# A change to a kernel

A Trainium2 kernel in raw Bass. Each change is traced through the code before it is run; then its result is given, and at the end why.

## The inputs

From the reference program:

~~~python
D_MODEL = 1024
BATCH = 1
SEQ = 512
DEPTH = 2
DEC_BATCH = 8
DEC_SEQ = 4
PAST_LEN = 4096
PAGE_SIZE = 128
GDN_HEADS = 4
GDN_DK = 128
GDN_DV = 128
GLA_HEADS = 4
GLA_DK = 64
GLA_DV = 128
GLA_GATE_RANK = 16
GLA_GATE_NORMALIZER = 16.0
SSD_HEADS = 8
SSD_HEADDIM = 64
SSD_GROUPS = 2
SSD_DSTATE = 128
CONV_WIDTH = 4
CHUNK = 64
D_FF = 2816
N_BRANCHES = 3
NORM_EPS = 1e-6
GDN_QK = GDN_HEADS * GDN_DK
GDN_V = GDN_HEADS * GDN_DV
GDN_CONV_DIM = 2 * GDN_QK + GDN_V
GLA_QK = GLA_HEADS * GLA_DK
GLA_V = GLA_HEADS * GLA_DV
SSD_INNER = SSD_HEADS * SSD_HEADDIM
SSD_BC = SSD_GROUPS * SSD_DSTATE
SSD_CONV_DIM = SSD_INNER + 2 * SSD_BC
IN_SIZES = (GDN_CONV_DIM, GDN_V, GDN_HEADS, GDN_HEADS,
            GLA_QK, GLA_QK, GLA_V, GLA_V, GLA_GATE_RANK,
            SSD_INNER, SSD_CONV_DIM, SSD_HEADS,
            N_BRANCHES * D_MODEL)
D_IN = sum(IN_SIZES)
kernel_name = 'hybrid_gdn_gla_ssd_macaron_step'
~~~

The reference program's inputs, by name, type and shape:

~~~text
x_prompt: float32 [1, 512, 1024]
x_sample: float32 [8, 4, 1024]
state_gdn_conv: float32 [2, 8, 3, 1536]
state_gdn: float32 [2, 8, 4, 128, 128]
state_gla: float32 [2, 8, 4, 64, 128]
state_ssd_conv: float32 [2, 8, 3, 1024]
state_ssd: float32 [2, 8, 8, 64, 128]
ffn1_norm_pre: float32 [2, 1024]
ffn1_norm_post: float32 [2, 1024]
ffn1_w_gate: float32 [2, 1024, 2816]
ffn1_w_up: float32 [2, 1024, 2816]
ffn1_w_down: float32 [2, 2816, 1024]
mix_norm_pre: float32 [2, 1024]
mix_norm_post: float32 [2, 1024]
w_in: float32 [2, 1024, 8224]
b_merge: float32 [2, 3, 1024]
gdn_conv_w: float32 [2, 1536, 4]
gdn_A_log: float32 [2, 4]
gdn_dt_bias: float32 [2, 4]
gdn_norm: float32 [2, 128]
gla_gate_up: float32 [2, 16, 256]
gla_gate_bias: float32 [2, 256]
gla_norm: float32 [2, 128]
ssd_conv_w: float32 [2, 1024, 4]
ssd_conv_b: float32 [2, 1024]
ssd_A_log: float32 [2, 8]
ssd_dt_bias: float32 [2, 8]
ssd_D: float32 [2, 8]
ssd_norm: float32 [2, 512]
w_br_gdn: float32 [2, 512, 1024]
w_br_gla: float32 [2, 512, 1024]
w_br_ssd: float32 [2, 512, 1024]
w_out: float32 [2, 1024, 1024]
ffn2_norm_pre: float32 [2, 1024]
ffn2_norm_post: float32 [2, 1024]
ffn2_w_gate: float32 [2, 1024, 2816]
ffn2_w_up: float32 [2, 1024, 2816]
ffn2_w_down: float32 [2, 2816, 1024]
~~~

## The kernel

This version passes the check below. Parts that the changes do not touch are left out, as marked.

~~~python
from contextlib import ExitStack
from itertools import product as product_of
import concourse.bass as bass
import numpy as np
from concourse import mybir
P = 128
D_MODEL, DEPTH, D_FF = 1024, 2, 2816
SEQ, DEC_BATCH, DEC_SEQ = 512, 8, 4
SAMPLE = DEC_BATCH * DEC_SEQ
T = SEQ + SAMPLE
HALF = T // 2
KD = D_MODEL // P
KF = D_FF // P
EPS = 1e-6
C = 128
CHUNKS = SEQ // C
STEPS = CHUNKS + 1
HEADS = 4
# ... lines 19 to 22 left out
LEVELS, SAMPLE_LEVELS = 7, 2
# ... lines 24 to 28 left out
CONV_TILES = 20
ROW_A, ROW_B, ROW_DT, ROW_R = 0, 32, 64, 96
(F1PRE, F1POST, MPRE, MPOST, F2PRE, F2POST) = range(0, 48, 8)
BMERGE, CONVW, CONVB = 48, 72, 152
GDNN, GLAN, SSDN, SSDD = 172, 173, 174, 178
SBIAS, ALOG, SIGN = 182, 183, 184
GLAB, GUP, NPRM = 192, 448, 704
IDENT, TRI, REV, MASK = 0, 128, 256, 384
ONES = MASK + LEVELS * 128
# ... lines 38 to 43 stand in the diff
B_FFN1, B_PROJ = 0, FFN_BLOCKS
B_MERGE = B_PROJ + 4 + 40
B_OUT = B_MERGE + 6 * KD
B_FFN2 = B_OUT + KD
BLOCKS = B_FFN2 + FFN_BLOCKS
RAW, SPLIT = 4, 2
# ... lines 50 to 53 left out
MULT, ADD, SUB, MIN, MAX = ALU.mult, ALU.add, ALU.subtract, ALU.min, ALU.max
# ... lines 55 to 58 left out
class Step:
    def __init__(self, layer, n, states, levels, cols, c):
        self.c = c
        self.layer, self.n, self.states, self.levels = layer, n, states, levels
        self.cols = cols
        self.prompt = states == 1
        self.once = layer * STEPS + c
# ... lines 66 to 71 stand in the diff
    return Step(layer, C, 1, LEVELS, bass.ds(c * C, C), c)
def sample_step(layer):
    return Step(layer, SAMPLE, DEC_BATCH, SAMPLE_LEVELS, slice(SEQ, T), CHUNKS)
ORDER = "clclcllggllgslggslgsglgslgslgslglglglgggg"
SAMPLE_ORDER = "clclcl" + "gsl" * 10 + "glgg"
# ... lines 77 to 84 left out
def trunk(nc, io):
    ctx = ExitStack()
    with ctx:
        base = -(-nc.sbuf_base // 64) * 64
        def at(name, offset, shape, dt=F32):
            return nc.alloc_sbuf_tensor_at(name, shape, dt, offset=base + offset)
        def sem(name):
            return ctx.enter_context(nc.semaphore(name))
        TB = T * 4
# ... lines 94 to 100 left out
        RING = place[0]
# ... lines 102 to 104 left out
        cst = put("cst", [P, NCONST])
# ... lines 106 to 113 left out
        R = place[0]
        assert base + R + 68 * TB <= nc.sbuf_usable_end, (base + R + 68 * TB, nc.sbuf_usable_end)
        def row(name, r, shape, dt=F32, more=0):
            return at(name, R + r * TB + more, shape, dt)
        hh, hl = row("hh", 0, [P, KD, T], F32R), row("hl", 8, [P, KD, T], F32R)
        ah, al = row("ah", 16, [P, KF, T], F32R), row("al", 38, [P, KF, T], F32R)
# ... lines 120 to 128 left out
        cs_in = row("cs_in", 65, [P, CONV_TILES, DEC_BATCH, 3])
        cs_p = row("cs_p", 66, [P, CONV_TILES, 3])
        cs_s = row("cs_s", 66, [P, CONV_TILES, DEC_BATCH, 3], more=256)
        assert 4 * 4 * PADW <= 5 * TB and 2 * 4 * PADW <= 3 * TB
        sp, se, sl = (row(s, 16 + SX + i, [P, T]) for i, s in enumerate(("sp", "se", "sl")))
        cm = at("cm", RSTD_POST, [P, T])
# ... lines 135 to 140 stand in the diff
            work(f"g{i}", i) for i in range(17))
        kqg = at("kqg", R + 2048 * 2, [P, 2, 512])
# ... lines 143 to 148 stand in the diff
        dtt, xsc = (at(s, R + 59 * TB + 1088 + 64 * i, [P, 2, 8]) for i, s in enumerate(("dtt", "xsc")))
        bx = at("bx", RING + 13312, [P, 512])
        kd_b, u_b = proj[:, SB:SB + 2, 0:512], proj[:, SC:SC + 2, 0:512]
        gla_places = dict(
            {n: at(f"t_{n}", RING + 17408 + 1024 * i, [P, 256]) for i, n in enumerate("gk a".split())},
            vt=at("t_vt", RING + 26624, [P, 512]),
# ... lines 155 to 158 left out
            att=at("t_att", RING + 30976, [P, HEADS * SAMPLE]),
            rc=at("t_rc", R + 58 * TB, [P, SAMPLE]), vc=at("t_vc", R + 58 * TB + 128, [P, 4 * SAMPLE]),
            z=at("t_z", R + 58 * TB + 1024, [P, 256]))
        F0, W0 = R + 60 * TB, RING + 24576
        gla_prompt = dict(
            dl=at("l_dl", F0, [P, LEVELS, 256]),
# ... lines 165 to 171 stand in the diff
            **{n: at(f"s_{n}", RING + 16384 + 2048 * i, [P, 512]) for i, n in enumerate("xd xe s bt".split())})
        ssd_places = dict(
            {n: at(f"u_{n}", RING + 1024 * i, [P, 256]) for i, n in enumerate("xbc ea dd ce".split())},
            yo=at("u_yo", RING + 4096, [P, 4 * SAMPLE]), xd=at("u_xd", RING + 5120, [P, 512]),
            bb=at("u_bb", RING + 7168, [P, 512]), xb=at("u_xb", RING + 9216, [P, 2, 512]),
            skq=at("u_skq", RING + 13312, [P, 2, 512]), bw=at("u_bw", RING + 15360, [P, 512]))
# ... lines 178 to 187 left out
        ps = ctx.enter_context(nc.psum_tensor("ps", [P, 8, 512], F32))
        ident, tri, rev = (cst[:, a:a + P] for a in (IDENT, TRI, REV))
# ... lines 190 to 202 left out
        def group(b, rows=DEC_SEQ):
# ... lines 204 to 208 left out
        started = sem("started")
        loaded = sem("loaded")
        prm_in = sem("prm_in")
        raw_full = [sem(f"raw_full{i}") for i in range(RAW)]
        hi_done, lo_done = sem("hi_done"), sem("lo_done")
        blk_done = sem("blk_done")
        sq_ready, sum_ready, ln_ready, rstd_ready = (sem(s) for s in ("sq_ready", "sum_ready", "ln_ready", "rstd_ready"))
        x_tmp, x_done = sem("x_tmp"), sem("x_done")
        hf_ready, hh_ready, hl_ready = sem("hf_ready"), sem("hh_ready"), sem("hl_ready")
        sil_done, prod_done = sem("sil_done"), sem("prod_done")
        ah_done, al_done = sem("ah_done"), sem("al_done")
        out_done = sem("out_done")
# ... lines 221 to 231 stand in the diff
            "bc d dx sa st tr ea ce att xd xe bt y yo yc su sm s mp skc wide").split()}
        zeroed = sem("zeroed")
        st_in = [sem(f"st_in{b}") for b in range(3)]
        st_prompt, st_out = sem("st_prompt"), sem("st_out")
        n_ = {s: sem("o_" + s) for s in ("yz", "sq", "ss", "ln", "rs", "t", "tz", "hi", "lo")}
        sg_done, mac_tmp, mac_done, mh_done, ml_done, bm_ready = (
            sem(s) for s in ("sg_done", "mac_tmp", "mac_done", "mh_done", "ml_done", "bm_ready"))
        saved = sem("saved")
        def value(eng, v):
            eng.compute_val(v)
            eng.wait_ge(started, 1)
            return v
        def further(eng, v):
            eng.compute_val(v)
            eng.wait_ge(loaded, 32)
            return v
        block = ctx.enter_context(nc.Block())
        @block.sync
        def _(sp_):
            sp_.dma_start(cst[:], io["cst"]).then_inc(loaded, 16)
            sp_.dma_start(x[:], io["x"].rearrange("p (k t) -> p k t", k=KD)).then_inc(loaded, 16)
            def blocks(layer, first, i, nks, source):
                for j, nk in enumerate(nks):
                    sp_.wait_ge(lo_done, value(sp_, layer * BLOCKS + i * len(nks) + (first + j + 1)))
                    sp_.dma_start(raw[:, j % RAW, 0:nk, :], source(j)).then_inc(raw_full[j % RAW], 16)
# ... lines 257 to 261 left out
                           lambda j: tiles("up", layer * (2 * UPS) + i * 4 + (which * UPS + j)))
# ... lines 263 to 267 left out
            def save_prompt_states(layer):
                for name, cols, live in (("gdn", 512, gs), ("gla", 256, ls), ("ssd", 512, ss_)):
                    sp_.dma_start(io["out_p_" + name][bass.ds(layer, 1)].rearrange("a p n -> (a p) n"), live[:, 0:cols]).then_inc(st_prompt, 16)
# ... lines 271 to 274 left out
            def load_states(layer):
                for b in range(3):
                    sp_.wait_ge((g_, l_, s_)[b]["s"], value(sp_, layer * STEPS + (CHUNKS + 1)))
                for b, (outside, inside) in enumerate(sample_states("in_", layer)):
                    sp_.dma_start(inside, outside).then_inc(st_in[b], 16)
            def save_states(layer):
                for b, (outside, inside) in enumerate(sample_states("out_s_", layer)):
                    sp_.wait_ge((g_, l_, s_)[b]["s"], value(sp_, layer * STEPS + (STEPS + 1)))
# ... lines 283 to 288 stand in the diff
            with sp_.Fori(0, DEPTH) as layer:
                sp_.wait_ge(x_done, value(sp_, layer * (3 * KD) + 1))
                sp_.dma_start(prm[:], io["prm"][bass.ds(layer, 1)].rearrange("a p n -> (a p) n")).then_inc(prm_in, 16)
                ffn(layer, 0, B_FFN1)
                blocks(layer, B_PROJ, 0, (2,) * 4,
# ... lines 294 to 300 left out
                sp_.wait_ge(st_prompt, value(sp_, layer * 48 + 48))
# ... lines 302 to 306 left out
            sp_.wait_ge(x_done, DEPTH * 3 * KD + 1)
            sp_.dma_start(io["y"].rearrange("p (k t) -> p k t", k=KD), x[:]).then_inc(saved, 16)
            sp_.wait_ge(saved, 16)
            sp_.wait_ge(cs_saved, DEPTH * 32)
            sp_.wait_ge(st_prompt, DEPTH * 48)
            sp_.wait_ge(st_out, DEPTH * 48)
        @block.gpsimd
        def _(pool):
            def blocks(layer, first, i, nks):
                for j, nk in enumerate(nks):
# ... lines 317 to 324 left out
                    pool.tensor_tensor(lo, src, hi.bitcast(F32), SUB).then_inc(lo_done, 1)
# ... lines 326 to 341 left out
        def _(pe):
# ... lines 343 to 402 left out
            def ffn(layer, which, first):
                pre_stats(layer, 4 * which)
                def up(i):
# ... lines 406 to 418 left out
            def common(step):
# ... lines 420 to 422 left out
                pe.wait_ge(both["cc"], value(pe, step.once + 1))
                pe.transpose(ps[0:n, 2, 0:P], cc[:, 0:n], ident).then_inc(both["tmp"], 1)
                yield
                pe.wait_ge(both["tm"], value(pe, step.once + 1))
                pe.matmul(ps[0:n, 3, 0:P], tri_n[0:n, 0:n], tm[0:n, :], start=True, stop=True)
                pe.matmul(ps[0:n, 3, P:2 * P], rev_n[0:n, 0:n], tm[0:n, :], start=True, stop=True)
                pe.matmul(ps[:, 3, 2 * P:2 * P + n], tm[0:n, :], tri_n[0:n, 0:n], start=True, stop=True).then_inc(both["cum"], 1)
                pe.wait_ge(g_["sq"], value(pe, step.once + 1))
# ... lines 431 to 440 left out
            def gdn(step):
# ... lines 442 to 455 left out
                last.then_inc(g_["kk"], 1)
                pe.wait_ge(g_["d"], value(pe, o + 1))
                for h in range(HEADS):
                    last = pe.transpose(ps[0:n, 2, h * P:(h + 1) * P], kn[:, h * n:(h + 1) * n], ident)
                last.then_inc(g_["kt"], 1)
                yield
                yield
                def through_state(bank, h, src):
# ... lines 464 to 493 stand in the diff
                            last = pe.transpose(ps[0:n, 3, h * P:(h + 1) * P], rt[:, h * n:(h + 1) * n], ident)
                        last.then_inc(g_["rtt"], 1)
# ... lines 496 to 516 stand in the diff
                pe.wait_ge(g_["u"], value(pe, o + 1))
                for h in range(HEADS):
                    last = pe.matmul(ps[:, 2, h * n:(h + 1) * n], uu[0:n, h * P:(h + 1) * P],
                                     att[0:n, h * n:(h + 1) * n], start=False, stop=True, skip_group_check=True)
                last.then_inc(g_["o"], 1)
                for h in range(HEADS):
                    last = pe.matmul(ps[:, 3, h * P:(h + 1) * P], kd[0:n, h * P:(h + 1) * P],
                                     uu[0:n, h * P:(h + 1) * P], start=True, stop=True)
                last.then_inc(g_["su"], 1)
                yield
            def gdn_sample(step):
                n, o = step.n, step.once
                pe.wait_ge(g_["bx"], value(pe, step.layer + 1))
                pe.wait_ge(both["rg"], further(pe, o + 1))
                pe.matmul(ps[:, 2, 0:2 * HEADS * n], ones, bx[:, 0:2 * HEADS * n], start=True, stop=True).then_inc(g_["bc"], 1)
# ... lines 532 to 537 left out
                last.then_inc(g_["kk"], 1)
# ... lines 539 to 545 left out
                last.then_inc(g_["mp"], 1)
                yield
                yield
                pe.wait_ge(g_["x"], value(pe, step.level + 1))
                pe.wait_ge(g_["ma"], further(pe, step.layer * 4 + 1))
# ... lines 551 to 553 left out
                last.then_inc(g_["xtt"], 1)
                pe.wait_ge(st_in[0], value(pe, step.layer * 16 + 16))
                pe.wait_ge(g_["kg"], further(pe, o + 1))
                pe.wait_ge(g_["atb"], further(pe, o + 1))
                for i, h in product_of(range(2), range(HEADS)):
                    for b in range(4 * i, 4 * i + 4):
                        last = pe.matmul(ps[group(b, 8), 2 + i, h * P:(h + 1) * P], kqs[:, h * 64 + b * 8:h * 64 + b * 8 + 8],
# ... lines 561 to 567 stand in the diff
                    last = pe.matmul(ps[0:n, 0, c], al_[0:n, c], xx[0:n, c], start=True, stop=True)
                last.then_inc(g_["p"], 1)
                yield
                pe.wait_ge(g_["pc"], value(pe, step.solve + 1))
                for h in range(HEADS):
# ... lines 573 to 575 left out
                pe.wait_ge(g_["ma"], value(pe, step.layer * 4 + 2))
# ... lines 577 to 580 left out
                last.then_inc(g_["mp"], 1)
                yield
                pe.wait_ge(g_["rt"], value(pe, o + 1))
                for h in range(HEADS):
                    last = pe.transpose(ps[0:n, 0, h * P:(h + 1) * P], rt[:, h * n:(h + 1) * n], ident)
                last.then_inc(g_["rtt"], 1)
                pe.wait_ge(g_["ma"], value(pe, step.layer * 4 + 3))
                for i in range(2):
                    for h in range(HEADS):
                        last = pe.transpose(ps[:, 2 + i, h * P:(h + 1) * P], kd_b[:, i, h * P:(h + 1) * P], ident)
# ... lines 591 to 597 stand in the diff
                last.then_inc(g_["up"], 1)
                pe.wait_ge(g_["kd"], value(pe, o + 1))
                for i, h in product_of(range(2), range(HEADS)):
                    for b in range(4 * i, 4 * i + 4):
                        last = pe.matmul(ps[group(b), 2 * i, h * P:(h + 1) * P],
                                         xt[0:n, h * n + DEC_SEQ * b:h * n + DEC_SEQ * (b + 1)],
                                         rr[0:n, h * P:(h + 1) * P], start=True, stop=True)
                last.then_inc(g_["mp"], 1)
# ... lines 606 to 612 left out
                for i, h in product_of(range(2), range(HEADS)):
                    for b in range(4 * i, 4 * i + 4):
                        if h == 0 and b == 0:
                            pe.wait_ge(g_["ma"], value(pe, step.layer * 4 + 4))
                        elif h == 0 and b == 3:
                            pe.wait_ge(g_["oc"], value(pe, o + 2))
                        elif h == 0 and b >= 4:
                            pe.wait_ge(g_["sa"], value(pe, step.layer * 7 + b - 3))
                        last = pe.matmul(ps[:, b % 4, h * P:(h + 1) * P], kd_b[group(b), i, h * P:(h + 1) * P],
                                         u_b[group(b), i, h * P:(h + 1) * P], start=True, stop=True)
                        if h == HEADS - 1:
                            last.then_inc(g_["su"], 1)
# ... lines 625 to 627 left out
            def gla(step):
                n, o = step.n, step.once
                L = gla_prompt
                pe.wait_ge(l_["rc"], value(pe, o + 1))
# ... lines 632 to 652 left out
                pe.wait_ge(l_["cp"], further(pe, step.score + step.levels + 1))
# ... lines 654 to 929 left out
        def _(act):
# ... lines 931 to 967 left out
            def view(a, k, n):
                return a[:, 0:k * n].rearrange("p (k t) -> p k t", k=k)
            def common(step):
                n, o = step.n, step.once
                act.wait_ge(g_["oc"], value(act, o + 1))
                act.activation(view(sq8, 8, n), proj[:, GQ:GQ + 8, step.cols], ACT.Square).then_inc(g_["sq"], 1)
                act.wait_ge(both["tmp"], value(act, o + 1))
                act.activation(tm[0:n, :], ps[0:n, 2, 0:P], ACT.Copy).then_inc(both["tm"], 1)
# ... lines 976 to 990 left out
                act.activation(rs8[:, 0:8 * n], rs8[:, 0:8 * n], ACT.Exp, scale=-0.5).then_inc(g_["rs"], 1)
                yield
            def gdn(step):
                n, o = step.n, step.once
                act.wait_ge(g_["bc"], value(act, o + 1))
                act.activation(eg[:, 0:4 * n], ps[:, 2, 0:4 * n], ACT.Exp).then_inc(g_["eg"], 1)
                yield
                act.wait_ge(g_["d"], value(act, o + 1))
                act.activation(dd[0:n, 0:4 * n], dd[0:n, 0:4 * n], ACT.Exp).then_inc(g_["dx"], 1)
# ... lines 1000 to 1013 stand in the diff
                act.activation(uu[0:n, :], ps[0:n, 1, :], ACT.Copy).then_inc(g_["u"], 1)
                act.wait_ge(g_["o"], value(act, o + 1))
                act.activation(proj[:, GV:GV + 4, step.cols], view(ps[:, 2, :], 4, n), ACT.Copy).then_inc(g_["oc"], 1)
                yield
            def gdn_sample(step):
                n, o = step.n, step.once
                def decay(*of):
                    for b in of:
# ... lines 1022 to 1024 left out
                        last.then_inc(g_["sm"], 1)
# ... lines 1026 to 1029 left out
                act.activation(dd[0:n, 0:4 * n], dd[0:n, 0:4 * n], ACT.Exp).then_inc(g_["dx"], 1)
                yield
                act.wait_ge(g_["mp"], value(act, step.layer * 3 + 1))
                column = ps[:, 1, 0:160].rearrange("p (i c) -> p i c", i=2)
                act.activation(rgt[:, :, :], column[:, :, 0:72], ACT.Exp)
                act.activation(dtt[:, :, :], column[:, :, 72:80], ACT.Copy).then_inc(g_["ma"], 1)
                yield
                act.wait_ge(g_["xtt"], value(act, o + 1))
                act.activation(xx[0:n, 0:4 * n], ps[0:n, 1, 0:4 * n], ACT.Copy).then_inc(g_["xi"], 1)
                yield
                act.wait_ge(g_["p"], value(act, step.solve + 1))
                act.activation(pp[0:n, 0:4 * n], ps[0:n, 0, 0:4 * n], ACT.Copy).then_inc(g_["pc"], 1)
                act.wait_ge(g_["sk"], value(act, o + 1))
                act.activation(g_skq[:, :].rearrange("p (i c) -> p i c", i=2), ps[:, 2:4, :], ACT.Copy).then_inc(g_["ma"], 1)
                yield
                decay(0, 1)
                act.wait_ge(g_["rt"], value(act, o + 1))
                act.activation(batches(qo[:, :], HEADS), by_batch_of(2, HEADS, 1), ACT.Copy).then_inc(g_["ma"], 1)
                yield
                act.wait_ge(g_["rtt"], value(act, o + 1))
                act.activation(rr[0:n, :], ps[0:n, 0, :], ACT.Copy).then_inc(g_["r"], 1)
                decay(2, 3)
                yield
                act.wait_ge(g_["up"], value(act, o + 1))
                act.activation(uu[0:n, :], ps[0:n, 1, :], ACT.Copy).then_inc(g_["u"], 1)
                act.wait_ge(g_["mp"], value(act, step.layer * 3 + 3))
                act.activation(u_b, ps[:, 0:3:2, :], ACT.Copy).then_inc(g_["ma"], 1)
# ... lines 1057 to 1061 left out
            def log_sigmoid(step, L):
                n, o = step.n, step.once
                act.wait_ge(l_["zt"], value(act, o + 1))
                for a, (func, scale, bias) in enumerate(((ACT.Abs, 1.0, 0.0), (ACT.Exp, -1.0, 0.0), (ACT.Ln, 1.0, 1.0))):
                    if a:
                        act.wait_ge(l_["a"], value(act, step.layer * (3 * STEPS) + 3 * step.c + a))
                    act.activation(L["a"][0:n, :], L["a" if a else "z"][0:n, :], func, scale=scale, bias=bias).then_inc(l_["a"], 1)
# ... lines 1069 to 1190 left out
            def branch_norms(layer):
# ... lines 1192 to 1209 left out
                def high(number, b):
# ... lines 1211 to 1310 left out
        def _(dve):
# ... lines 1312 to 1319 left out
            def scale(k, wcol):
                return dve.scalar_tensor_tensor(out=hf[:, k, :], in0=x[:, k, :], scalar=prm[:, wcol + k:wcol + k + 1],
                                                in1=rstd[:, :], op0=MULT, op1=MULT)
            def low(layer, number, k):
# ... lines 1324 to 1403 left out
            def view(a, k):
                return a.rearrange("p (k t) -> p k t", k=k)
            def over(a, k):
                n, m = a.shape
                return a.rearrange("p (k t) -> p k t", k=1).to_broadcast([n, k, m])
            def each(a, m):
                n, k = a.shape
                return a.rearrange("p (k t) -> p k t", t=1).to_broadcast([n, k, m])
            def causal_of(step):
                return cst[:, CAUSAL:CAUSAL + P] if step.prompt else cst[0:SAMPLE, CAUSAL_S:CAUSAL_S + SAMPLE]
            def common(step):
                n, o = step.n, step.once
                dve.wait_ge(g_["oc"], value(dve, o + 1))
# ... lines 1417 to 1425 left out
                if not step.prompt:
                    dve.wait_ge(g_["brb"], value(dve, o + 1))
                    dve.tensor_tensor(view(bx[:, 0:16 * n], 16), over(br[:, 0:n], 16), each(cst[:, ROWS:ROWS + 16], n), MULT).then_inc(g_["bx"], 1)
                yield
            def keys_and_decays(step, spread_a):
# ... lines 1431 to 1434 left out
                dve.scalar_tensor_tensor(out=view(qn[:, 0:w], 4), in0=proj[:, GQ:GQ + 4, step.cols], scalar=GDN_SCALE,
                                         in1=view(rs8[:, 0:w], 4), op0=MULT, op1=MULT).then_inc(g_["qk"], 1)
# ... lines 1437 to 1444 left out
            def level(step, l):
                n, w = step.n, HEADS * step.n
                m = cst[0:n, MASK + l * P:MASK + l * P + n]
                return dve.tensor_tensor(view(al_[0:n, 0:w], 4), view(aa[0:n, 0:w], 4), over(m, 4), MULT)
            def first_levels(step, kk, kq, spread_b):
                n, o = step.n, step.once
                w = HEADS * n
                dve.wait_ge(g_["kk"], value(dve, o + 1))
                dve.wait_ge(g_["dx"], further(dve, o + 1))
                dve.tensor_tensor(aa[0:n, 0:w], kk, dd[0:n, 0:w], MULT)
                dve.tensor_tensor(att[0:n, 0:w], kq, dd[0:n, 0:w], MULT).then_inc(g_["at"], 1)
                dve.wait_ge(g_["at"], value(dve, o + 1))
# ... lines 1457 to 1466 stand in the diff
                keys_and_decays(step, ps[:, 2, :])
                yield
                dve.wait_ge(g_["qk"], value(dve, o + 1))
                dve.tensor_tensor(kg[:, 0:w], kn[:, 0:w], eg[:, 0:w], MULT)
                dve.tensor_tensor(qg[:, 0:w], qn[:, 0:w], eg[:, 0:w], MULT).then_inc(g_["kg"], 1)
# ... lines 1472 to 1501 stand in the diff
                    last = dve.scalar_tensor_tensor(out=s, in0=s, scalar=eg[:, h * n + n - 1:h * n + n],
                                                    in1=ps[:, 3, h * P:(h + 1) * P], op0=MULT, op1=ADD)
                last.then_inc(g_["s"], 1)
                yield
            def gdn_sample(step):
# ... lines 1507 to 1516 left out
                last.then_inc(g_["kg"], 1)
# ... lines 1518 to 1522 left out
                dve.wait_ge(g_["q"], value(dve, step.solve + 1))
                dve.wait_ge(g_["x"], further(dve, step.level + 1))
                dve.tensor_tensor(xt[0:n, 0:w], xt[0:n, 0:w], ps[0:n, 1, w:2 * w], SUB).then_inc(g_["x"], 1)
                dve.wait_ge(g_["x"], value(dve, step.level + 2))
                dve.tensor_tensor(view(xt[0:n, 0:w], 4), view(xt[0:n, 0:w], 4), each(tm[0:n, ROW_B:ROW_B + 4], n), MULT).then_inc(g_["tb"], 1)
                dve.wait_ge(g_["mp"], value(dve, step.layer * 3 + 2))
                dve.tensor_tensor(batches(rt[:, 0:w], HEADS), proj[:, GV:GV + 4, step.cols].rearrange("p h (b t) -> p h b t", t=DEC_SEQ),
                                  by_batch_of(2, HEADS, 0), SUB).then_inc(g_["rt"], 1)
# ... lines 1531 to 1538 left out
                dve.wait_ge(g_["ma"], further(dve, step.layer * 4 + 3))
                dve.tensor_tensor(proj[:, GV:GV + 4, step.cols], view(qo[:, :], 4), view(ps[:, 3, 0:w], 4), ADD).then_inc(g_["oc"], 1)
                yield
                for b in range(DEC_BATCH):
                    dve.wait_ge(g_["su"], value(dve, step.update + b + 1))
                    dve.wait_ge(g_["sm"], further(dve, step.layer * DEC_BATCH + b + 1))
                    s = states[:, b, :]
                    dve.tensor_tensor(s, s, ps[:, b % 4, :], ADD).then_inc(g_["s" if b == DEC_BATCH - 1 else "sa"], 1)
                    if b % 2:
                        yield
            def gate_inputs(step, L):
                n, o = step.n, step.once
                w = 2 * n
                dve.wait_ge(l_["oc"], value(dve, o + 1))
# ... lines 1553 to 1555 left out
                dve.tensor_copy(L["rc"][96:128, 0:n], proj[96:128, SMALL, step.cols]).then_inc(l_["rc"], 1)
                dve.tensor_copy(view(L["vc"][:, 0:4 * n], 4), proj[:, LV:LV + 4, step.cols]).then_inc(l_["vc"], 1)
# ... lines 1558 to 1561 left out
                dve.tensor_copy(view(L["ks"][:, 0:w], 2), proj[:, LK:LK + 2, step.cols]).then_inc(l_["qk"], 1)
# ... lines 1563 to 1672 left out
                    last = dve.scalar_tensor_tensor(out=S["dd"][0:n, h * n:(h + 1) * n], in0=spread_dt(h),
                                                    scalar=gc[0:n, ROW_DT + h:ROW_DT + h + 1], in1=causal_of(step),
                                                    op0=SUB, op1=MIN)
# ... lines 1676 to 1697 left out
                    last = dve.tensor_tensor(view(S["dd"][0:n, c], 4), view(S["dd"][0:n, c], 4), over(ps[0:n, 7, g * n:(g + 1) * n], 4), MULT)
# ... lines 1699 to 1732 left out
                    last = dve.tensor_tensor(view(S["dd"][0:n, c], 4), view(S["dd"][0:n, c], 4), over(ps[0:n, 7, g * n:(g + 1) * n], 4), MULT)
# ... lines 1734 to 1745 left out
                dve.tensor_tensor(S["xb"][:, :, :].rearrange("p i (h m) -> p i h m", m=64),
                                  ps[:, 6:8, :].rearrange("p i (h m) -> p i h m", m=64),
                                  xsc[:, :, :].rearrange("p i (h m) -> p i h m", m=1).to_broadcast([P, 2, SSD_HEADS, 64]),
                                  MULT).then_inc(s_["xe"], 1)
# ... lines 1750 to 1848 left out
def pack(a):
# ... lines 1850 to 1897 left out
    cst = np.zeros((P, NCONST), np.float32)
# ... lines 1899 to 1909 left out
    cst[:n, REV_S:REV_S + n] = same & (j > i)[:n, :n]
    for at_, r in enumerate((*range(ROW_A, ROW_A + 4), *range(ROW_B, ROW_B + 4), *range(ROW_DT, ROW_DT + 8))):
        cst[r, ROWS + at_] = 1.0
    cst[:, EPSC] = EPS
    cst[:, CAUSAL:CAUSAL + P] = np.where(i >= j, 0.0, BARRED)
# ... lines 1915 to 1920 stand in the diff
    out["in_gdn"] = a["state_gdn"].transpose(0, 3, 1, 2, 4).reshape(DEPTH, P, DEC_BATCH, 512)
    gla = a["state_gla"].reshape(DEPTH, DEC_BATCH, 2, 2, 64, P)
    out["in_gla"] = gla.transpose(0, 3, 4, 1, 2, 5).reshape(DEPTH, P, DEC_BATCH, 256)
    out["in_ssd"] = a["state_ssd"].transpose(0, 4, 1, 2, 3).reshape(DEPTH, P, DEC_BATCH, 512)
    return {k: np.ascontiguousarray(v) for k, v in out.items()}
# ... lines 1926 to 1940 left out
    return tuple(np.ascontiguousarray(o) for o in outs)
def kernel(**inputs):
# ... lines 1943 to 1946 left out
    io = {k: nc.dram_tensor("in_" + k, v.shape, mybir.dt.from_np(v.dtype), kind="ExternalInput").ap() for k, v in arrays.items()}
    for k, shape in OUTS.items():
        io[k] = nc.dram_tensor("res_" + k, shape, F32, kind="ExternalOutput").ap()
# ... lines 1950 to 1952 left out
~~~

## The check

Each version is built for the chip and then run in the instruction-level simulator with its race detector on. The run must end, and the outputs must be finite and agree with the reference within bounds. A version can fail by a data race, a semaphore race, a deadlock, NaN or inf, wrong values, a read of memory that it has not written, or a refusal by the build. The simulator fills memory that was never written with NaN and refuses most reads of bytes that still belong to an earlier tile.

## Change 1, to the kernel above

~~~diff
--- before.py
+++ after.py
@@ -38,6 +38,8 @@
 TRI_S, REV_S, ROWS, EPSC, EPSROW = ONES + 128, ONES + 160, ONES + 192, ONES + 208, ONES + 209
 CAUSAL, CAUSAL_S = ONES + 212, ONES + 340
 NCONST = ONES + 372
+B = 64
+BLOCK_LEVELS = 6
 BARRED = -30000.0
 UPS, DOWNS = 2 * KF, 3 * KD
 FFN_BLOCKS = UPS + DOWNS
@@ -66,6 +68,7 @@
         self.solve = layer * SOLVES + c * (LEVELS - 1)
         self.inner = (layer * CHUNKS + c) * (LEVELS - 2)
         self.level = layer * (CHUNKS * LEVELS + SAMPLE_LEVELS) + c * LEVELS
+        self.block = layer * (CHUNKS * BLOCK_LEVELS + SAMPLE_LEVELS) + c * BLOCK_LEVELS
         self.score = layer * SCORES + c * (LEVELS + 1)
         self.update = layer * (CHUNKS + DEC_BATCH) + c
 def prompt_step(layer, c):
@@ -135,6 +138,7 @@
         cc, tm, gc = (row(s, 57, [P, P], more=512 * i) for i, s in enumerate(("cc", "tm", "gc")))
         br, rg = (row(s, 59, [P, P], more=512 * i) for i, s in enumerate(("br", "rg")))
         states = row("states", 60, [P, DEC_BATCH, 512])
+        blk = row("blk", 57, [P, BLOCK_LEVELS + 1, B], more=2048)
         def work(name, k, units=1, dt=F32):
             return at(name, R + 2048 * k, [P, 512 * units], dt)
         (kn, qn, _, _, eg, dd, aa, att, al_, xx, xt, pp, rt, rr, uu, kd, gs) = (
@@ -143,6 +147,11 @@
         kg, qg = kqg[:, 0, :], kqg[:, 1, :]
         kqs = at("kqs", R + 2048 * 2, [P, 2 * HEADS * SAMPLE])
         sq8, rs8 = work("sq8", 0, 2), work("rs8", 5, 2)
+        def half_slots(names, k):
+            return (at(s, R + 2048 * k + 1024 * i, [P, HEADS * B]) for i, s in enumerate(names))
+        al2 = tuple(half_slots(("al_even", "al_odd"), 8))
+        (xb, aab), (xtb, xo), (ppb, aax) = (half_slots(s, 9 + i) for i, s in enumerate(
+            (("xb", "aab"), ("xtb", "xo"), ("ppb", "aax"))))
         g_skq = work("g_skq", 13, 2)
         qo = at("g_qo", R + 2048 * 12 + 1024, [P, P])
         rgt = at("rgt", R + 59 * TB + 512, [P, 2, 72])
@@ -165,7 +174,7 @@
             **{n: at(f"l_{n}", F0 + 7168 + 2048 * i, [P, 512]) for i, n in enumerate(("att", "vc", "vt"))},
             **{n: at(f"l_{n}", F0 + 13312 + 1024 * i, [P, 256]) for i, n in enumerate("z a gk bt".split())},
             **{n: at(f"l_{n}", W0 + 1024 * i, [P, 256]) for i, n in enumerate("eb er qs qe kd ks kt s".split())},
-            rc=at("l_rc", R + 58 * TB, [P, P]))
+            rc=at("l_rc", R + 57 * TB + 1536, [P, P]))
         ls = gla_prompt["s"]
         ssd_prompt = dict(
             {n: at(f"s_{n}", RING + 4096 * i, [P, 1024]) for i, n in enumerate("xbc ea dd ce".split())},
@@ -221,11 +230,12 @@
         evict_done, small_done = sem("evict_done"), sem("small_done")
         pad_zero, tap, conv_done, csil_done = (sem(s) for s in ("pad_zero", "tap", "conv_done", "csil_done"))
         cs_loaded, cs_saved, cw_ready = sem("cs_loaded"), sem("cs_saved"), sem("cw_ready")
+        blk_in = sem("blk_in")
         narrow = {s: sem("n_" + s) for s in ("act", "dve")}
         both = {s: sem("r_" + s) for s in "cc tmp tm cum rg br".split()}
         g_ = {s: sem("g_" + s) for s in (
             "xx qx xtt bc d dx brb sq ss ln rs qk kk kt eg kg at atb xi kd al p pc q x "
-            "tb sk rt rtt r up u o oc su sm s bx mp ma sa").split()}
+            "tb cx sk rt rtt r up u o oc su sm s bx mp ma sa").split()}
         l_ = {s: sem("l_" + s) for s in (
             "rc z zt a g1 gk b bt qk qe dl d1 d2 ml at cp vc vtp vt kdp kt o oc su sm s mp ma sa").split()}
         s_ = {s: sem("s_" + s) for s in (
@@ -283,6 +293,8 @@
                     sp_.dma_start(outside, inside).then_inc(st_out, 16)
             def save_conv(layer):
                 sp_.wait_ge(conv_done, value(sp_, layer * CONV_TILES + CONV_TILES))
+                sp_.wait_ge(csil_done, value(sp_, layer * CONV_TILES + CONV_TILES + 2))
+                sp_.dma_start(blk[:, :, :], io["blk"].rearrange("p (l c) -> p l c", c=B)).then_inc(blk_in, 16)
                 sp_.dma_start(io["out_p_conv"][bass.ds(layer, 1)].rearrange("a p t c -> (a p) t c"), cs_p[:, :, :]).then_inc(cs_saved, 16)
                 sp_.dma_start(io["out_s_conv"][bass.ds(layer, 1)].rearrange("a p t n -> (a p) t n"),
                               cs_s[:, :, :, :].rearrange("p t b c -> p t (b c)")).then_inc(cs_saved, 16)
@@ -464,30 +476,30 @@
                     c = slice(h * n, (h + 1) * n)
                     return pe.matmul(ps[:, bank, c], gs[:, h * P:(h + 1) * P], src[:, c], start=(h == 0), stop=(bank == 3),
                                      skip_group_check=True)
+                def blocks_of(bank, a, b):
+                    for h in range(HEADS):
+                        c = slice(h * B, (h + 1) * B)
+                        for r in (slice(0, B), slice(B, P)):
+                            last = pe.matmul(ps[r, bank, c], a[r, c], ident[r, r] if b is ident else b[r, c], start=True, stop=True)
+                    return last
                 pe.wait_ge(g_["x"], value(pe, step.level + 1))
-                for h in range(HEADS):
-                    c = slice(h * n, (h + 1) * n)
-                    last = pe.transpose(ps[0:n, 0, c], xt[0:n, c], ident[0:n, 0:n])
-                last.then_inc(g_["xtt"], 1)
+                blocks_of(0, xtb, ident).then_inc(g_["xtt"], 1)
                 pe.wait_ge(g_["s"], value(pe, o + 1))
                 pe.wait_ge(zeroed, further(pe, step.layer * 3 + 1))
-                pe.wait_ge(g_["kg"], further(pe, o + 1))
+                pe.wait_ge(g_["cx"], further(pe, o + 1))
+                pe.wait_ge(g_["kg"], value(pe, o + 1))
                 for h in range(HEADS):
                     last = through_state(3, h, kg)
                 last.then_inc(g_["sk"], 1)
                 yield
-                for l in range(step.levels - 1):
-                    final = l == step.levels - 2
-                    pe.wait_ge(g_["al"], value(pe, step.level + l + 2))
+                for l in range(BLOCK_LEVELS - 1):
+                    pe.wait_ge(g_["al"], value(pe, step.block + l + 2))
                     if l == 0:
                         pe.wait_ge(g_["xi"], further(pe, o + 1))
                         pe.wait_ge(g_["kd"], further(pe, o + 1))
                     else:
                         pe.wait_ge(g_["xx"], further(pe, step.inner + l))
-                    for h in range(HEADS):
-                        c = slice(h * n, (h + 1) * n)
-                        last = pe.matmul(ps[0:n, 0, c], al_[0:n, c], xx[0:n, c], start=True, stop=True)
-                    last.then_inc(g_["p"], 1)
+                    blocks_of(0, al2[(l + 1) % 2], xb).then_inc(g_["p"], 1)
                     if l == 0:
                         pe.wait_ge(g_["rt"], value(pe, o + 1))
                         for h in range(HEADS):
@@ -496,21 +508,31 @@
                     yield
                     pe.wait_ge(g_["pc"], value(pe, step.solve + l + 1))
                     pe.wait_ge(g_["x"], further(pe, step.level + l + 1))
-                    if not final:
-                        for h in range(HEADS):
-                            c = slice(h * n, (h + 1) * n)
-                            last = pe.matmul(ps[0:n, 1, c], xt[0:n, c], pp[0:n, c], start=True, stop=True)
-                        last.then_inc(g_["qx"], 1)
+                    blocks_of(1, xtb, ppb).then_inc(g_["qx"], 1)
+                    blocks_of(2, ppb, xtb).then_inc(g_["q"], 1)
+                    yield
+                def corner(bank, out, a, b, rows):
                     for h in range(HEADS):
-                        c = slice(h * n, (h + 1) * n)
-                        last = pe.matmul(ps[0:n, 2, c], pp[0:n, c], xt[0:n, c], start=True, stop=True)
-                    last.then_inc(g_["q"], 1)
-                    yield
-                pe.wait_ge(g_["r"], value(pe, o + 1))
-                pe.wait_ge(g_["tb"], further(pe, o + 1))
-                for h in range(HEADS):
-                    last = pe.matmul(ps[0:n, 1, h * P:(h + 1) * P], xt[0:n, h * n:(h + 1) * n],
-                                     rr[0:n, h * P:(h + 1) * P], start=True, stop=True)
+                        c = slice(h * B, (h + 1) * B)
+                        last = pe.matmul(ps[out, bank, c], a[rows, c], b[rows, c], start=True, stop=True)
+                    return last
+                low, high = slice(0, B), slice(B, P)
+                pe.wait_ge(g_["xx"], value(pe, step.inner + BLOCK_LEVELS - 1))
+                corner(0, high, aax, xb, low).then_inc(g_["p"], 1)
+                pe.wait_ge(g_["x"], value(pe, step.level + BLOCK_LEVELS))
+                pe.wait_ge(g_["r"], further(pe, o + 1))
+                for h in range(HEADS):
+                    for r in (low, high):
+                        pe.matmul(ps[r, 1, h * P:(h + 1) * P], xtb[r, h * B:(h + 1) * B], rr[r, h * P:(h + 1) * P],
+                                  start=(h == 0), stop=(r is low), skip_group_check=True)
+                yield
+                pe.wait_ge(g_["pc"], value(pe, step.solve + BLOCK_LEVELS))
+                corner(2, low, ppb, xtb, high).then_inc(g_["q"], 1)
+                yield
+                pe.wait_ge(g_["x"], value(pe, step.level + BLOCK_LEVELS + 1))
+                for h in range(HEADS):
+                    last = pe.matmul(ps[high, 1, h * P:(h + 1) * P], xo[low, h * B:(h + 1) * B], rr[low, h * P:(h + 1) * P],
+                                     start=False, stop=True, skip_group_check=True)
                 last.then_inc(g_["up"], 1)
                 for h in range(HEADS):
                     through_state(2, h, qg)
@@ -561,7 +583,7 @@
                                          states[:, b, h * P:(h + 1) * P], start=True, stop=True)
                 last.then_inc(g_["sk"], 1)
                 yield
-                pe.wait_ge(g_["al"], value(pe, step.level + 2))
+                pe.wait_ge(g_["al"], value(pe, step.block + 2))
                 pe.wait_ge(g_["xi"], further(pe, o + 1))
                 for h in range(HEADS):
                     c = slice(h * n, (h + 1) * n)
@@ -591,7 +613,7 @@
                 last.then_inc(g_["kt"], 1)
                 yield
                 pe.wait_ge(g_["r"], value(pe, o + 1))
-                pe.wait_ge(g_["tb"], further(pe, o + 1))
+                pe.wait_ge(g_["tb"], further(pe, step.layer + 1))
                 for h in range(HEADS):
                     last = pe.matmul(ps[0:n, 1, h * P:(h + 1) * P], xt[0:n, h * n:(h + 1) * n],
                                      rr[0:n, h * P:(h + 1) * P], start=True, stop=True)
@@ -1000,14 +1022,18 @@
                 yield
                 yield
                 act.wait_ge(g_["xtt"], value(act, o + 1))
-                act.activation(xx[0:n, 0:4 * n], ps[0:n, 0, 0:4 * n], ACT.Copy).then_inc(g_["xi"], 1)
-                yield
-                for l in range(step.levels - 1):
+                act.activation(xb[:, :], ps[:, 0, 0:HEADS * B], ACT.Copy).then_inc(g_["xi"], 1)
+                yield
+                for l in range(BLOCK_LEVELS):
                     act.wait_ge(g_["p"], value(act, step.solve + l + 1))
-                    act.activation(pp[0:n, 0:4 * n], ps[0:n, 0, 0:4 * n], ACT.Copy).then_inc(g_["pc"], 1)
+                    r = slice(0 if l < BLOCK_LEVELS - 1 else B, P)
+                    act.activation(ppb[r, :], ps[r, 0, 0:HEADS * B], ACT.Copy).then_inc(g_["pc"], 1)
                     if l == 0:
                         act.wait_ge(g_["rtt"], value(act, o + 1))
-                        act.activation(rr[0:n, :], ps[0:n, 3, :], ACT.Copy).then_inc(g_["r"], 1)
+                        for h in range(HEADS):
+                            last = act.activation(rr[:, h * P:(h + 1) * P], ps[:, 3, h * P:(h + 1) * P], ACT.Copy,
+                                                  scale=tm[:, ROW_B + h:ROW_B + h + 1])
+                        last.then_inc(g_["r"], 1)
                     yield
                     yield
                 act.wait_ge(g_["up"], value(act, o + 1))
@@ -1457,10 +1483,33 @@
                 dve.tensor_tensor(aa[0:n, 0:w], spread_b[0:n, 0:w], aa[0:n, 0:w], MULT).then_inc(g_["atb"], 1)
                 dve.wait_ge(g_["atb"], value(dve, o + 1))
                 level(step, 0).then_inc(g_["al"], 1)
-                dve.wait_ge(g_["al"], value(dve, step.level + 1))
+                dve.wait_ge(g_["al"], value(dve, step.block + 1))
                 dve.tensor_tensor(view(xt[0:n, 0:w], 4), over(ident[0:n, 0:n], 4), view(al_[0:n, 0:w], 4), SUB).then_inc(g_["x"], 1)
                 dve.wait_ge(g_["x"], value(dve, step.level + 1))
                 level(step, 1).then_inc(g_["al"], 1)
+            def block_level(l):
+                return dve.tensor_tensor(view(al2[l % 2][:, :], 4), view(aab[:, :], 4), over(blk[:, l, :], 4), MULT)
+            def blocks_and_levels(step):
+                n, o = step.n, step.once
+                w = HEADS * n
+                def block(a, r, c):
+                    return view(a, 4)[r, :, c]
+                low, high = slice(0, B), slice(B, P)
+                dve.wait_ge(g_["kk"], value(dve, o + 1))
+                dve.wait_ge(g_["dx"], further(dve, o + 1))
+                dve.tensor_tensor(aa[:, :], ps[:, 0, 0:w], dd[:, 0:w], MULT).then_inc(g_["at"], 1)
+                dve.wait_ge(g_["at"], value(dve, o + 1))
+                for r in (low, high):
+                    last = dve.tensor_tensor(view(aab[r, :], 4), block(ps[:, 3, :], r, r), block(aa[:, :], r, r), MULT)
+                last.then_inc(g_["atb"], 1)
+                dve.wait_ge(g_["atb"], value(dve, o + 1))
+                dve.wait_ge(blk_in, further(dve, step.layer * 16 + 16))
+                block_level(0).then_inc(g_["al"], 1)
+                dve.wait_ge(g_["al"], value(dve, step.block + 1))
+                dve.tensor_tensor(view(xtb[:, :], 4), over(blk[:, BLOCK_LEVELS, :], 4), view(al2[0][:, :], 4), SUB).then_inc(g_["x"], 1)
+                block_level(1).then_inc(g_["al"], 1)
+                dve.tensor_tensor(view(aax[low, :], 4), block(ps[:, 3, :], low, high), block(aa[:, :], low, high), MULT)
+                dve.tensor_tensor(att[:, 0:w], ps[:, 1, 0:w], dd[:, 0:w], MULT).then_inc(g_["cx"], 1)
             def gdn(step):
                 n, o = step.n, step.once
                 w = HEADS * n
@@ -1472,30 +1521,30 @@
                 dve.wait_ge(g_["kt"], value(dve, o + 1))
                 dve.tensor_tensor(view(kd[0:n, :], 4), view(ps[0:n, 2, :], 4), each(rg[0:n, ROW_A:ROW_A + 4], P), MULT).then_inc(g_["kd"], 1)
                 yield
-                first_levels(step, ps[0:n, 0, 0:w], ps[0:n, 1, 0:w], ps[:, 3, :])
+                blocks_and_levels(step)
                 yield
                 dve.wait_ge(g_["sk"], value(dve, o + 1))
                 dve.tensor_tensor(view(rt[:, 0:w], 4), proj[:, GV:GV + 4, step.cols], view(ps[:, 3, 0:w], 4), SUB).then_inc(g_["rt"], 1)
                 yield
-                for l in range(step.levels - 1):
-                    dve.wait_ge(g_["p"], value(dve, step.solve + l + 1))
-                    if l < step.levels - 2:
-                        level(step, l + 2).then_inc(g_["al"], 1)
+                for l in range(BLOCK_LEVELS - 1):
+                    if l < BLOCK_LEVELS - 2:
+                        dve.wait_ge(g_["p"], value(dve, step.solve + l + 1))
+                        block_level(l + 2).then_inc(g_["al"], 1)
                     yield
-                    if l < step.levels - 2:
-                        dve.wait_ge(g_["qx"], value(dve, step.inner + l + 1))
-                        if l:
-                            dve.wait_ge(g_["xx"], further(dve, step.inner + l))
-                        else:
-                            dve.wait_ge(g_["xi"], further(dve, o + 1))
-                        dve.tensor_tensor(xx[0:n, 0:w], xx[0:n, 0:w], ps[0:n, 1, 0:w], SUB).then_inc(g_["xx"], 1)
+                    dve.wait_ge(g_["qx"], value(dve, step.inner + l + 1))
+                    if l:
+                        dve.wait_ge(g_["xx"], further(dve, step.inner + l))
+                    else:
+                        dve.wait_ge(g_["xi"], further(dve, o + 1))
+                    dve.tensor_tensor(xb[:, :], xb[:, :], ps[:, 1, 0:HEADS * B], SUB).then_inc(g_["xx"], 1)
                     dve.wait_ge(g_["q"], value(dve, step.solve + l + 1))
                     dve.wait_ge(g_["x"], further(dve, step.level + l + 1))
-                    dve.tensor_tensor(xt[0:n, 0:w], xt[0:n, 0:w], ps[0:n, 2, 0:w], SUB).then_inc(g_["x"], 1)
-                    if l == step.levels - 2:
-                        dve.wait_ge(g_["x"], value(dve, step.level + step.levels))
-                        dve.tensor_tensor(view(xt[0:n, 0:w], 4), view(xt[0:n, 0:w], 4), each(tm[0:n, ROW_B:ROW_B + 4], n), MULT).then_inc(g_["tb"], 1)
+                    dve.tensor_tensor(xtb[:, :], xtb[:, :], ps[:, 2, 0:HEADS * B], SUB).then_inc(g_["x"], 1)
                     yield
+                yield
+                dve.wait_ge(g_["q"], value(dve, step.solve + BLOCK_LEVELS))
+                dve.tensor_scalar(xo[0:B, :], ps[0:B, 2, 0:HEADS * B], -1.0, None, MULT).then_inc(g_["x"], 1)
+                yield
                 dve.wait_ge(g_["su"], value(dve, step.update + 1))
                 for h in range(HEADS):
                     s = gs[:, h * P:(h + 1) * P]
@@ -1915,6 +1964,12 @@
     cst[:n, CAUSAL_S:CAUSAL_S + n] = np.where(same & (i >= j)[:n, :n], 0.0, BARRED)
     cst[:, EPSROW] = EPS * D_MODEL / P
     out["cst"] = cst
+    blk = np.zeros((P, BLOCK_LEVELS + 1, B), np.float32)
+    rows = np.arange(P)[:, None] % B
+    for l in range(BLOCK_LEVELS):
+        blk[:, l, :] = cst[:B, MASK + l * P:MASK + l * P + B][rows[:, 0]]
+    blk[:, BLOCK_LEVELS, :] = rows == np.arange(B)[None, :]
+    out["blk"] = blk.reshape(P, (BLOCK_LEVELS + 1) * B)
     cs = np.concatenate([a["state_gdn_conv"], a["state_ssd_conv"]], 3)
     cs = cs.reshape(DEPTH, DEC_BATCH, 3, CONV_TILES, P).transpose(0, 4, 3, 1, 2)
     out["in_conv"] = cs.reshape(DEPTH, P, CONV_TILES * DEC_BATCH * 3)
~~~

### Trace

1. Hunks in order.
 - Constants `B = 64` and `BLOCK_LEVELS = 6`.
 - `Step.block`, a new base for `al`.
 - `blk` at row 57 + 2048 B, shape [P,7,64].
 - Half slots 8 to 11: `al2`, `xb`/`aab`, `xtb`/`xo`, `ppb`/`aax`.
 - `l_rc` moved to 57·TB+1536.
 - Semaphores `blk_in` and `g_["cx"]`.
 - `save_conv` gains a wait on `csil_done` and the `blk` load.
 - PE `gdn` has block matmuls in banks 0, 1, 2, corner products, a split `up` in bank 1, and a wait on `cx`.
 - PE `gdn_sample` has new counts for `al` and `tb`.
 - ACT copies to `xb` and `ppb`, and writes `rr` scaled by `tm`.
 - DVE has `blocks_and_levels` and a new solve loop.
 - The host builds `out["blk"]`.

2. Space for `blk` and `rc`. TB = 544·4 = 2176. `cc`, `tm` and `gc` take 57·TB+0..1536. `l_rc` takes 1536..2048 and `blk` takes 2048..3840, which is 58·TB−128..58·TB+1664. `br` starts at 59·TB. The prompt buffers are therefore disjoint. The sample's `t_rc` (58·TB, 128 B), `t_vc` (to +640) and `t_z` (+1024..2048) do overlap `blk`. Does a prompt step read `blk` after they are written? The only readers of `blk` are DVE instructions in prompt steps, and `rc` and `vc` of the sample step are DVE writes traced after those steps. Each layer loads `blk` again. No stale read shows.

3. Half slots. HEADS·B·4 = 1024 B, and two fill one 2048 B slot. Slots 8, 9, 10, 11 were `al_`, `xx`, `xt`, `pp`, which prompt steps no longer touch. `aa` stays at slot 6. They fit.

4. The `blk` load. `blk_in` gets 16 per layer and DVE waits for `step.layer * 16 + 16`: 16, then 32. The producer waits for `csil_done` at 22 and 42. The increments of `csil_done` are in left-out lines, so whether two extra ones exist cannot be settled here.

5. `al` counts. A prompt step gives `block_level(0)`, `block_level(1)`, then levels 2..5 at l = 0..3, six in all. The sample gives 2. The base per layer is 4·6+2 = 26, so layer 1 starts at 26. PE at l = 0 wants block+2 and at l = 4 wants block+6. The last `al` is the sixth. These agree, and the sample's block+2 is 26 in layer 0, which is 24+2.

6. `x`, `p`, `pc`, `q`, `qx`, `xx`.
 - `x`: 1 initial, 5 in the loop, 1 for `xo`, that is 7 = LEVELS, matching `level`.
 - `p`, `pc` and `q`: 5+1 = 6 = LEVELS−1.
 - `qx` and `xx`: 5 = LEVELS−2, matching `inner`.
 - `tb` now rises only in the sample, and its wait became `step.layer + 1`.

 All of these balance.

7. PSUM. In `blocks_of`, rows 0:64 write partitions 0:64 and rows 64:128 write 64:128, so different row tiles reach different quadrants. For `up`, `start=(h == 0)` clears bits once in each half, and heads 1..3 write disjoint columns where the bits are clear. The Trainium skill's PSUM page gives exactly that behaviour: a matmul without the first flag overwrites where the bit is clear and adds where it is set. The later `ps[high, 1, ...]` adds onto set bits. Before it, PE waits for `x` level+7, which follows `q` from a matmul issued after the high-half products. Since the skill's TensorE page says matmuls complete in program order, those products have finished. Bank 1 was last read by DVE for `xx` inner+5, which is awaited.

8. Is bank 3 safe against `through_state(3, h, kg)`? DVE reads bank 3 for `aab` and `aax` before the `att` instruction that carries `cx`. PE waits for `cx` before writing bank 3, so the write is ordered after these reads wherever the wait's count is right. That count is the next thing to test.

9. `cx` count. The increment is `dve.tensor_tensor(att[:, 0:w], ps[:, 1, 0:w], dd[:, 0:w], MULT).then_inc(g_["cx"], 1)`, inside `blocks_and_levels`, which only the prompt `gdn` calls. The wait is `pe.wait_ge(g_["cx"], further(pe, o + 1))` with `o = step.once = layer * STEPS + c`. CHUNKS is 512/128 = 4 and STEPS is 5.
 - Layer 0: c = 0 wants 1 and gets 1; c = 1 wants 2 and gets 2; c = 3 wants 4 and gets 4.
 - The sample step runs `first_levels`, which increments `at`, `atb`, `al` and `x` but not `cx`. The name enters the semaphore dictionary only in this diff, so no unchanged left-out line can index it; it would have been a missing key before.
 - Layer 1, c = 0: o = 5, so the wait wants 6. `cx` holds 4, and this step's DVE work makes it 5.

10. Can a sixth increment arrive anyway? It belongs to layer 1, c = 1. After `blocks_and_levels`, DVE's next part of `gdn` in c = 0 starts with `dve.wait_ge(g_["sk"], value(dve, o + 1))`. `sk` is raised by the PE matmuls that stand behind the `cx` wait. DVE needs `sk` to go on to c = 1, and PE needs `cx` = 6 to raise `sk`. Neither queue can pass the other. The companion waits on `kg`, `s` and `xtt` use o+1 for semaphores with a sample increment too (the sample's `kg` and `xtt` are printed), while `cx` lacks one.

11. Remaining places. ACT reads `tm` as a [P,1] scale; it wrote `tm` in `common`, and between the two stand waits on results of PE, which itself waited for `both["tm"]`. `ppb[64:, :]` at l = 5 is written after `blocks_of(2, ppb, xtb)` finished, since `p` number 6 follows it on PE. `xo` is written on 0:64 and read on `low` only. No earlier fault appears.

12. Weighing. Layer 0 should run through on the printed lines. At the first prompt chunk of layer 1, PE asks `cx` for 6 while at most 5 can ever be reached, on every schedule. The unseen `csil_done` count could only produce another hang. The forecast is a deadlock between PE and DVE.

Verdict before the run: it deadlocks (chance of passing: 3 in 100).

### Result

The version deadlocked.

~~~text
DeadlockException: Deadlock detected!
simulate(): machine quiescent with 6 timeline(s) still parked — deadlock:
  Core 0: PE waits for DVE, DVE waits for PE.
  The program has branches, so an instruction said to be still to come may never run.
  Core 0: PE is stuck at I-4023 (EventSemaphore, just before kernel.py:477): g_cx (Sem168) is 5 and must be >= 6. DVE I-10923 (TensorTensor, kernel.py:1512) adds 1 on each pass of its loop, and DVE is stuck in that loop at I-12318.
  Core 0: DVE is stuck at I-12318 (FusedRegOps, just before kernel.py:1527): g_sk (Sem169) is 5 and must be >= 6. PE I-4027 (Matmult, kernel.py:477) adds 1 on each pass of its loop, and PE is stuck in that loop at I-4023; 1 more instruction would add to it.
  Core 0: SP is stuck at I-530 (EventSemaphore, just before kernel.py:289): g_s (Sem179) is 6 and must be >= 10. DVE I-11187 (TensorScalarPtr, kernel.py:1551) adds 1 on each pass of its loop, and DVE is stuck in that loop at I-12318; 1 more instruction would add to it.
  Core 0: PL is stuck at I-12149 (FusedRegOps, just before kernel.py:335): raw_full0 (Sem103) is 1392 and must be >= 1408. SP I-237 (DMACopy, kernel.py:266) adds 16 on each pass of its loop, and SP is stuck in that loop at I-530; 13 more instructions would add to it.
  Core 0: ACT is stuck at I-9277 (Activation, kernel.py:1030): g_p (Sem163) is 25 and must be >= 26. PE I-4049 (Matmult, kernel.py:483) adds 1 on each pass of its loop, and PE is stuck in that loop at I-4023; 6 more instructions would add to it.
~~~

## Trying a fix

Steps 9 and 10 found this: PE is stuck because `g_cx` is 5 and must be >= 6, and DVE is stuck because `g_sk` is 5 and must be >= 6. Only the `cx` wait counts a sample increment that does not exist, so that wait is the place to mend.

~~~diff
--- before.py
+++ after.py
@@ -487,5 +487,5 @@
                 pe.wait_ge(g_["s"], value(pe, o + 1))
                 pe.wait_ge(zeroed, further(pe, step.layer * 3 + 1))
-                pe.wait_ge(g_["cx"], further(pe, o + 1))
+                pe.wait_ge(g_["cx"], further(pe, step.layer * CHUNKS + step.c + 1))
                 pe.wait_ge(g_["kg"], value(pe, o + 1))
                 for h in range(HEADS):
~~~

The wait now asks for 1 to 4 in layer 0 and 5 to 8 in layer 1, which is the number that DVE reaches in each prompt step. It still orders PE behind the bank 3 and `att` work. In layer 1 DVE passed its `blk_in` wait, so `csil_done` did reach 42. The block algebra recounts correctly. The remaining risks are the output values, never compared so far, and left-out lines that use the changed counts. Chance of passing: 87 in 100.

The patched version passed the check.

The pass confirms that a `cx` wait counted in prompt steps ends the deadlock, and that finite outputs agree with the reference within bounds; the patched version was not run on a chip. The patch cures the fault: PE still waits for the same chunk's reads of bank 3 and bank 1, so no order is added and no part of the change is given up.

## Why change 1 failed

The rule comes from the code: a semaphore that only prompt steps raise must be awaited by a count of prompt steps. The waits on `xx` and `qx` keep to it through `step.inner`. Before the change PE needed no separate semaphore at this point. PE's wait on `x` stood behind every read that `first_levels` makes of the `kk`, `kq` and `spread_b` banks. The change moved the `aax` and `att` work behind the first `x`, and `cx` had to take over that protection.

A chip should hang too (not run): the missing increment follows from the program's counts, and the Trainium skill's page on debugging hangs lists unsatisfiable semaphore waits as a cause.

The trace in hindsight. The forecast was right. Steps 9 and 10 decided it, and the message confirms both.

Step 12 overreaches: "The unseen `csil_done` count could only produce another hang". A threshold met too early could also let the `blk` load overwrite bytes still in use, so a hang was not the only possibility. Step 4 rested on left-out lines. The failing run already showed that the `csil_done` wait of layer 1 was met, because DVE raises `cx` for the fifth time only behind its wait for `blk_in` at 32. The pass of the patched version settles the load for the checker. Step 2 named `t_z` among the overlaps but traced only the writes of `rc` and `vc`; that pass covers this as well.

To carry over. When a new semaphore is raised only in one kind of step, check at the first step of the second layer that its wait counts those steps alone, not a step index that also counts the other kind.
